# Retention and pooling mixer, then an eight-head product-key expert layer

A Trainium2 kernel in raw Bass, and a series of changes to it. Each change is traced through the code, then its result is given.

The sync engine streams weight tiles into a four-slot ring; the scalar engine makes a rounded high part and the vector engine the remainder, and the tensor engine sums three products per tile into `bank`. After the mixer and its output projection, the query scores are reduced on the vector engine to sixteen experts per head and token. For the low half of the expert dot products, the sync engine loads `peer_u_low` into `t_ring`, the tensor engine multiplies each key's two halves with `h2_t`, and the scalar engine copies each result from `bank` to `plane`. Expert rows for the upper half land in `g_ring` and are reduced on the vector engine, while one-hot matmuls pick the low results out of `plane`. Semaphores, several with starting credits, order the rings: `t_free` and `low_full` count finished halves, `t_landed` counts loads, and `low_copied` counts copies.

## The inputs

The reference program's inputs, by name, type and shape:

~~~text
x: float32 [1, 256, 2048]
norm1_w: float32 [1, 2048]
w_in: float32 [1, 2048, 11264]
w_ret_o: float32 [1, 2048, 2048]
w_pool_lin: float32 [1, 4, 256, 256]
pool_scale: float32 [1, 1024]
w_pool_o: float32 [1, 1024, 2048]
w_out: float32 [1, 2048, 2048]
norm2_w: float32 [1, 2048]
peer_w_q: float32 [1, 2048, 2048]
peer_sub_keys: float32 [1, 2, 128, 128]
peer_u: float32 [1, 16384, 2048]
peer_v: float32 [1, 16384, 2048]
final_norm_w: float32 [2048]
~~~

## The kernel

This version passes the check below. Parts that the changes do not touch are left out, as marked.

~~~python
from contextlib import ExitStack
import numpy as np
import concourse.bass as bass
from concourse import mybir
F32 = mybir.dt.float32
F32R = mybir.dt.float32r
BF16 = mybir.dt.bfloat16
U32 = mybir.dt.uint32
ALU = mybir.AluOpType
ACT = mybir.ActivationFunctionType
AX_X = mybir.AxisListType.X
P = 128
D = 2048
SEQ = 256
NB = SEQ // P
KC = D // P
HEADS, DK, DV = 8, 128, 256
Q_DIM, V_DIM = HEADS * DK, HEADS * DV
POOL_WINDOWS = (2, 4, 8, 16)
POOL_GROUPS, POOL_DIM = len(POOL_WINDOWS), 1024
POOL_GDIM = POOL_DIM // POOL_GROUPS
POOL_KC = POOL_DIM // P
PEER_HEADS, NKEYS, TOPK = 8, 128, 16
EPS = 1e-6
ROPE_BASE = 10000.0
NEG = -3.0e38
SLAB = 1024
HALF = 512
BANKS = NB * (SLAB // HALF)
# ... lines 30 to 33 left out
MIX_COLS = GATE0
MIX_SLABS = MIX_COLS // SLAB
GATE_SLABS = 2 * D // SLAB
D_SLABS = D // SLAB
S_MIX = 0
S_GATE = S_MIX + MIX_SLABS
S_RET = S_GATE + GATE_SLABS
S_POOL = S_RET + D_SLABS
S_OUT = S_POOL + D_SLABS
S_Q = S_OUT + D_SLABS
S_END = S_Q + D_SLABS
def first_tile(slab):
    short = min(max(slab - S_POOL, 0), D_SLABS)
    return slab * KC - short * (KC - POOL_KC)
TILES = first_tile(S_END)
W_RING = 4
LEAD = W_RING - 1
G_RING = 4
T_RING = 8
T_LAST = T_RING // 2
E_RING = 4
UNITS = NB * PEER_HEADS
HEADS_PER_SLAB = SLAB // (2 * NKEYS)
HALF_D = D // 2
LOW_KC = HALF_D // P
GROUP = 4
GROUPS = SEQ // GROUP
PICK_GROUPS = 1
PICK_UNITS = GROUPS // (TOPK * PICK_GROUPS)
UNIT_TOKENS = SEQ // PICK_UNITS
SPREAD_UNITS = GROUPS // TOPK
SCORE_KEYS = UNITS * 2 * NKEYS // SEQ
ROOM_KEYS = NKEYS - SCORE_KEYS - NB * SLAB // SEQ - T_LAST * HALF // SEQ
def constants():
    half = DK // 2
    inv_freq = (ROPE_BASE ** (-np.arange(half, dtype=np.float32) / half)).astype(np.float32)
    ang = np.arange(SEQ, dtype=np.float32)[:, None] * inv_freq[None, :]
    rope = np.stack([np.cos(ang), np.sin(ang)], 1).astype(np.float32)
    log_g = np.log(1.0 - 2.0 ** (-5.0 - np.arange(HEADS, dtype=np.float64)))
    diff = np.arange(SEQ)[None, :] - np.arange(P)[:, None]
    decay = np.where(diff[:, None] >= 0, np.exp(log_g[None, :, None] * np.maximum(diff, 0)[:, None]), 0.0)
    decay = decay * DK ** -0.5
    mask = decay.astype(np.float32)
    band = np.zeros((NB, P, POOL_GROUPS, SEQ), np.float32)
    for g, w in enumerate(POOL_WINDOWS):
        for t in range(SEQ):
            lo = max(0, t - w + 1)
            for s in range(lo, t + 1):
                band[s // P, s % P, g, t] = 1.0 / (t + 1 - lo) - (1.0 if s == t else 0.0)
    band = np.ascontiguousarray(band.transpose(1, 2, 0, 3))
    return {
        "rope": rope,
        "mask": mask.reshape(P, -1),
        "band": band.reshape(P, -1),
        "ident": np.eye(P, dtype=np.float32),
        "iota": np.tile(np.arange(NKEYS, dtype=np.float32), (P, 1)),
    }
def build(nc, a, out):
    with ExitStack() as ctx:
        def sb(name, shape, dt=F32):
            return ctx.enter_context(nc.sbuf_tensor(name, shape, dt))
        def sem(name):
            return ctx.enter_context(nc.semaphore(name))
# ... lines 97 to 136 left out
        probs = probs_picks[:, 0:768].rearrange("p (r t) -> p r t", r=2)
        first_hot = probs_picks[:, :].rearrange("p (m n k) -> p m n k", m=2, n=GROUP)
        second_hot = qk_tmp[:, :].rearrange("p (m t) -> p m t", m=2)
        pick_int = probs_picks[:, 0:3 * SEQ].bitcast(U32).rearrange("p (n t) -> p n t", n=3)
        expert_f = probs_picks[:, 3 * SEQ:4 * SEQ]
        low_dots = probs_picks[:, 2 * SEQ:3 * SEQ]
        h2_t = final_w[:, :].rearrange("p (k t) -> p k t", k=LOW_KC)
        with ExitStack() as lay:
            def first(name, shape, dt=F32):
                return lay.enter_context(nc.sbuf_tensor(name, shape, dt))
            act_hi = first("act_hi", [P, KC, SEQ], F32R)
            act_lo = first("act_lo", [P, KC, SEQ], F32R)
            pact_hi = first("pact_hi", [P, POOL_KC, SEQ], F32R)
            pact_lo = first("pact_lo", [P, POOL_KC, SEQ], F32R)
            w_hi = first("w_hi", [P, W_RING, SLAB], F32R)
            w_lo = first("w_lo", [P, W_RING, SLAB], F32R)
            w_raw = first("w_raw", [P, W_RING, SLAB])
            rows = first("rows", [P, NB, MIX_COLS])
            w_lin = first("w_lin", [P, POOL_GROUPS, 2, POOL_GDIM])
        with ExitStack() as lay:
            lay.enter_context(nc.sbuf_tensor("under_tables", [P, 2 * KC * SEQ], F32))
            mask = lay.enter_context(nc.sbuf_tensor("mask_sb", [P, HEADS, SEQ], F32))
            band = lay.enter_context(nc.sbuf_tensor("band_sb", [P, POOL_GROUPS, NB, SEQ], F32))
        with ExitStack() as lay:
            lay.enter_context(nc.sbuf_tensor("under_t_extra", [P, ROOM_KEYS * SEQ], F32))
            t_extra = lay.enter_context(nc.sbuf_tensor("t_extra", [P, T_RING - T_LAST, HALF], F32))
            q_rows = lay.enter_context(nc.sbuf_tensor("q_rows", [P, NB, SLAB], F32))
            scores = lay.enter_context(nc.sbuf_tensor("scores", [P, D_SLABS, NB, SLAB], F32))
        plane = sb("plane", [P, NKEYS, SEQ])
        h2 = sb("h2", [P, NB, D])
        v_room = sb("v_room", [P, G_RING, HALF_D])
        e_ring = h2[:, :, :].rearrange("p b (r c) -> p (b r) c", r=2)
        t_ring = [h2[:, r // 2, (r % 2) * HALF:(r % 2 + 1) * HALF] for r in range(T_LAST)]
        t_ring += [t_extra[:, r, :] for r in range(T_RING - T_LAST)]
        g_ring = v_room[:, :, :]
        h_rows = rows[:, :, 0:D]
        norm1 = rows[:, 0, D:2 * D]
        norm2 = v_room[:, 2:4, :].rearrange("p r c -> p (r c)")
        junk = v_room[:, 0:2, :].rearrange("p r c -> p (r c)")
        pooled = rows[:, 0, 0:2 * SLAB].rearrange("p (k t) -> p k t", k=POOL_KC)
        rope_tmp = rows[:, 0, G0:G0 + 2 * SLAB]
        bank = ctx.enter_context(nc.psum_tensor("bank", [P, BANKS, HALF], F32))
        misc = ctx.enter_context(nc.psum_tensor("misc", [P, 4, HALF], F32))
        x_landed = sem("x_landed")
        norm1_landed = sem("norm1_landed")
        const_landed = sem("const_landed")
# ... lines 183 to 260 left out
        AHEAD = TOPK
# ... lines 262 to 270 left out
        CONSTS = 16 * len(const_loads)
        class Steps:
            def __init__(self, eng, semaphore, base=0, apart=None):
                self.eng, self.sem, self.base, self.n, self.apart = eng, semaphore, base, 0, apart
            def __call__(self, ins):
                self.n += 1
                ins.then_inc(self.sem, 1)
                self.eng.wait_ge(self.sem, self.base + self.n)
                if self.apart is not None:
                    self.eng.sem_inc(self.apart, 1)
        block = ctx.enter_context(nc.Block())
        @block.sync
        def _(sp):
            sp.dma_start(x_sb[:, :, :], a["x"].rearrange("(t p) d -> p t d", p=P)).then_inc(x_landed, 16)
            sp.dma_start(norm1, a["norm1_w"].rearrange("(o d) -> o d", o=1).to_broadcast([P, D])).then_inc(norm1_landed, 16)
            def slab_tiles(w, col, t0, kc):
                for k in range(kc):
                    if not (isinstance(t0, int) and t0 + k < W_RING):
                        sp.wait_ge(tile_lo, t0 + (k + 1 - W_RING))
                    sp.dma_start(w_raw[:, k % W_RING, :], w[k * P:(k + 1) * P, bass.ds(col, SLAB)])\
                        .then_inc(tile_landed[k % W_RING], 16)
            sp.dma_start(ident[:, :], a["ident"]).then_inc(x_landed, 16)
            slab_tiles(a["w_in"], 0, 0, KC)
            for dst, src in const_loads:
                sp.dma_start(dst, src).then_inc(const_landed, 16)
            with sp.Fori(1, MIX_SLABS + GATE_SLABS) as j:
                slab_tiles(a["w_in"], j * SLAB, j * KC, KC)
            with sp.Fori(0, D_SLABS) as j:
                slab_tiles(a["w_ret_o"], j * SLAB, first_tile(S_RET) + j * KC, KC)
            sp.wait_ge(lin_full, POOL_GROUPS)
            sp.dma_start(norm2, a["norm2_w"].rearrange("(o d) -> o d", o=1).to_broadcast([P, D])).then_inc(norm2_landed, 16)
            with sp.Fori(0, D_SLABS) as j:
                slab_tiles(a["w_pool_o"], j * SLAB, first_tile(S_POOL) + j * POOL_KC, POOL_KC)
            with sp.Fori(0, D_SLABS) as j:
                slab_tiles(a["w_out"], j * SLAB, first_tile(S_OUT) + j * KC, KC)
            with sp.Fori(0, D_SLABS) as j:
                slab_tiles(a["peer_w_q"], j * SLAB, first_tile(S_Q) + j * KC, KC)
            sp.wait_ge(turned, 32)
            for first, last, ring in ((0, ROOM_KEYS, T_RING), (ROOM_KEYS, NKEYS, T_LAST)):
                with sp.Fori(first // BANKS, last // BANKS) as i:
                    for n in range(BANKS):
                        for s in range(2):
                            sp.wait_ge((t_free, low_full)[s], BANKS * i + (n + 1 + (T_RING - ring) // 2))
                            r = (2 * n + s) % ring
                            sp.dma_start(t_ring[r], a["peer_u_low"][:, bass.ds((BANKS * i + n) * SLAB + s * HALF, HALF)])\
                                .then_inc(t_landed[r], 16)
            sp.wait_ge(low_full, BANKS + NKEYS)
            sp.dma_start(final_w[:, :], a["final_norm_w"].rearrange("(o d) -> o d", o=1).to_broadcast([P, D])).then_inc(final_landed, 16)
            sp.wait_ge(g_free, AHEAD + G_RING + UNITS * TOPK)
            with sp.Fori(0, NKEYS // E_RING) as i:
                for r in range(E_RING):
                    sp.wait_ge(e_free, i * E_RING + r + 1)
                    sp.dma_start(e_ring[:, r, :], a["peer_v"][bass.ds((i * E_RING + r) * P, P), 0:HALF_D])\
                        .then_inc(e_landed[r], 16)
            for b in range(NB):
                sp.wait_ge(final_ready, b + 1)
                sp.dma_start(out[b * P:(b + 1) * P, :], h2[:, b, :]).then_inc(stored, 16)
            sp.wait_ge(stored, 16 * NB)
        @block.tensor
        def _(pe):
            pe.sem_inc(split_free, W_RING)
            pe.sem_inc(e_free, E_RING)
            pe.sem_inc(hot_free, 2)
            pe.sem_inc(t_free, BANKS)
            pe.sem_inc(low_full, BANKS)
            pe.sem_inc(picked_full, 2)
            def slab(s, t0, kc, hi, lo):
                for k in range(kc):
                    r = k % W_RING
                    pe.wait_ge(tile_lo, t0 + k + 1)
                    for t in range(NB):
                        for h in range(2):
                            b = 2 * t + h
                            if k == 0:
                                pe.wait_ge(bank_free, 4 * s + b + 1)
                            o = bank[:, b, :]
                            rh, rl = w_hi[:, r, h * HALF:(h + 1) * HALF], w_lo[:, r, h * HALF:(h + 1) * HALF]
                            lh, ll = hi[:, k, t * P:(t + 1) * P], lo[:, k, t * P:(t + 1) * P]
                            pe.matmul(o, lh, rh, start=(k == 0), stop=False)
                            pe.matmul(o, lh, rl, start=False, stop=False)
                            m = pe.matmul(o, ll, rh, start=False, stop=(k == kc - 1))
                            if k == kc - 1:
                                m.then_inc(bank_full, 1)
                    (pe.drain() if k == kc - 1 else m).then_inc(split_free, 1)
            def turn(stage, src, ready):
                for f in range(8):
                    j, t, h = f // 4, (f // 2) % 2, f % 2
                    for s, n in ready(f):
                        pe.wait_ge(s, n)
                    if stage or f >= 4:
                        pe.wait_ge(turned_lo, 8 * stage + f - 3)
                    for c in range(4):
                        col = j * SLAB + h * HALF + c * P
                        m = pe.transpose(misc[:, f % 4, c * P:(c + 1) * P], src[:, t, col:col + P], ident[:, :])
                    m.then_inc(turned, 1)
# ... lines 366 to 446 left out
                    m.then_inc(q_turned, 1)
                pe.wait_ge(q_lo, 4 * (j + 1))
                for t in range(NB):
                    for c in range(8):
                        o = misc[:, 2 * t + c // 4, (c % 4) * P:(c % 4 + 1) * P]
                        lh, ll = pact_hi[:, c, t * P:(t + 1) * P], pact_lo[:, c, t * P:(t + 1) * P]
                        rh, rl = keys_hi[:, c % 2, :], keys_lo[:, c % 2, :]
                        pe.matmul(o, lh, rh, start=True, stop=False)
                        pe.matmul(o, lh, rl, start=False, stop=False)
                        m = pe.matmul(o, ll, rh, start=False, stop=True)
                    m.then_inc(key_scores, 1)
            pe.wait_ge(bank_free, 4 * S_END + BANKS)
            for first, last, ring in ((0, ROOM_KEYS, T_RING), (ROOM_KEYS, NKEYS, T_LAST)):
                with pe.Fori(first // BANKS, last // BANKS) as i:
                    for n in range(BANKS):
                        pe.wait_ge(low_copied, i * BANKS + n + 1)
                        for s in range(2):
                            r = (2 * n + s) % ring
                            per_round = 2 * BANKS // ring
                            before = first // BANKS * (1 - per_round)
                            pe.wait_ge(t_landed[r], (i * per_round + (before + (2 * n + s) // ring + 1)) * 16)
                            for k in range(LOW_KC // 2):
                                m = pe.matmul(bank[:, n, 0:SEQ], t_ring[r][:, k * P:(k + 1) * P], h2_t[:, s * LOW_KC // 2 + k, :],
                                              start=(s == 0 and k == 0), stop=(s == 1 and k == LOW_KC // 2 - 1))
                            m.then_inc((t_free, low_full)[s], 1)
            pe.wait_ge(experts_flat, 1)
            pe.wait_ge(low_copied, BANKS + NKEYS)
            for b in range(NB):
                m = pe.transpose(bank[:, 0, b * P:(b + 1) * P], expert_f[:, b * P:(b + 1) * P], ident[:, :])
            m.then_inc(experts_turned, 1)
            def turn_keys(g, m):
                pe.wait_ge(keys_copied, g + 1)
                pe.wait_ge(second_ready, g + 1)
                for n in range(GROUP):
                    i = pe.matmul(misc[:, m, n * P:(n + 1) * P], second_bf[:, m, n * P:(n + 1) * P], ident_bf[:, :],
                                  start=True, stop=True)
                i.then_inc(hot_free, 1)
            def pick_rows(g, m):
                pe.wait_ge(keys_copied, g + 3)
                pe.wait_ge(picked_read, g + 1)
                for n in range(GROUP):
                    i = pe.matmul(misc[:, 2 + m, n * P:(n + 1) * P], keys_t[:, m, n * P:(n + 1) * P],
                                  plane[:, :, bass.ds(g * GROUP + n, 1)].rearrange("p k o -> p (k o)"), start=True, stop=True)
                i.then_inc(picked_full, 1)
            pe.wait_ge(scores_copied, NB * D_SLABS)
            pe.wait_ge(ident_ready, 1)
            turn_keys(0, 0)
            with pe.Fori(0, GROUPS // 2 - 1) as i:
                for m in range(2):
                    turn_keys(2 * i + (m + 1), 1 - m)
# ... lines 497 to 509 left out
            with pe.Fori(0, GROUPS // 4) as i:
                for q in range(4):
                    pe.wait_ge(spread_copied, i * 4 + q + 1)
                    pe.wait_ge(second_ready, i * 4 + (GROUPS + q + 1))
                    pe.wait_ge(first_ready, i * 4 + q + 1)
                    for n in range(GROUP):
                        m = pe.matmul(misc[:, q, n * P:(n + 1) * P], second_hot[:, q % 2, n * P:(n + 1) * P],
                                      first_hot[:, q % 2, n, :], start=True, stop=True)
                    m.then_inc(hot_free, 1)
            pe.wait_ge(zeros_ready, 1)
            pe.wait_ge(weights_ready, 1)
# ... lines 521 to 536 left out
        def _(act):
# ... lines 538 to 542 left out
            def tiles(t0, k0, n):
                for k in range(k0, k0 + n):
                    r = k % W_RING
                    act.wait_ge(split_free, t0 + k + 1)
                    act.wait_ge(tile_landed[r], landed(t0, k))
                    act.activation(w_hi[:, r, :], w_raw[:, r, :], ACT.Copy).then_inc(tile_hi, 1)
            def landed(t0, k):
                return t0 * (16 // W_RING) + 16 * (k // W_RING + 1)
            def turned_high(stage):
                for f in range(8):
                    n = 8 * stage + f + 1
                    j, t, h = f // 4, (f // 2) % 2, f % 2
                    c = (j * SLAB + h * HALF) // P
                    act.wait_ge(turned, n)
                    if stage == 3 and j == 0:
                        act.activation(h2_t[:, c:c + 4, t * P:(t + 1) * P],
                                       misc[:, f % 4, :].rearrange("p (c t) -> p c t", c=4), ACT.Copy)
                    act.activation(act_hi[:, c:c + 4, t * P:(t + 1) * P],
                                   misc[:, f % 4, :].rearrange("p (c t) -> p c t", c=4), ACT.Copy).then_inc(turned_hi, 1)
            def squares(n0):
                for t in range(NB):
                    step(act.activation(junk, x_sb[:, t, :], ACT.Square, accum_out=norm_a[:, t:t + 1]))
                act.sem_inc(squares_done, 1)
                act.wait_ge(norm_step, n0)
                act.activation(norm_c[:, 0:NB], norm_b[:, 0:NB], ACT.Sqrt).then_inc(root_done, 1)
            act.wait_ge(x_landed, 32)
            squares(1)
            act.activation(ident_bf[:, :], ident[:, :], ACT.Copy).then_inc(ident_ready, 1)
            tiles(0, 0, LEAD)
            turned_high(0)
# ... lines 573 to 581 left out
            for i in range(HEADS + 2):
# ... lines 583 to 588 left out
                if i >= 2:
                    h = i - 2
                    act.wait_ge(y_full, h + 1)
                    act.activation(rows[:, :, V0 + h * DV:V0 + (h + 1) * DV],
                                   misc[:, 3, :].rearrange("p (t c) -> p t c", t=NB), ACT.Copy).then_inc(y_copied, 1)
            for f in range(POOL_GROUPS):
                act.wait_ge(pooled_full, f + 1)
# ... lines 596 to 606 left out
            act.activation(norm_c[:, :], norm_b[:, :], ACT.Sqrt).then_inc(root_done, 1)
            act.activation(keys_hi[:, :, :], keys_raw, ACT.Copy).then_inc(keys_hi_done, 1)
            for first, last in ((0, V0 // SLAB), (V0 // SLAB, GATE_SLABS)):
                if first:
# ... lines 611 to 628 left out
            def q_copy(j):
                for b in range(BANKS):
                    act.wait_ge(bank_full, 4 * (S_Q + j) + b + 1)
                    act.activation(q_rows[:, b // 2, (b % 2) * HALF:(b % 2 + 1) * HALF], bank[:, b, :], ACT.Copy)\
                        .then_inc(bank_free, 1)
                for f in range(4):
                    t, g = f // 2, f % 2
                    act.wait_ge(q_turned, 4 * j + f + 1)
                    act.activation(pact_hi[:, 4 * g:4 * g + 4, t * P:(t + 1) * P],
                                   misc[:, f, :].rearrange("p (c t) -> p c t", c=4), ACT.Copy).then_inc(q_hi, 1)
                for t in range(NB):
                    act.wait_ge(key_scores, NB * j + t + 1)
                    act.activation(scores[:, j, t, :], misc[:, 2 * t:2 * t + 2, :].rearrange("p b c -> p (b c)"), ACT.Copy)\
                        .then_inc(scores_copied, 1)
            tiles(first_tile(S_Q), LEAD, KC)
            q_copy(0)
            tiles(first_tile(S_Q + 1), LEAD, KC - LEAD)
            q_copy(1)
            for first, last in ((0, NKEYS - SCORE_KEYS), (NKEYS - SCORE_KEYS, NKEYS)):
                if first:
                    act.wait_ge(topk_done, UNITS)
                    act.activation(gate[:, :, :], gate[:, :, :], ACT.Exp).then_inc(exp_done, 1)
                with act.Fori(first // BANKS, last // BANKS) as i:
                    for n in range(BANKS):
                        act.wait_ge(low_full, i * BANKS + (n + 1 + BANKS))
                        act.activation(plane[:, bass.ds(i * BANKS + n, 1), :].rearrange("p o t -> p (o t)"),
                                       bank[:, n, 0:SEQ], ACT.Copy).then_inc(low_copied, 1)
            def second_keys(rows_of, g, m, base, n_steps):
                act.wait_ge(hot_free, g + (base + 1))
                for n in range(GROUP):
                    i = act.activation(rows_of[:, m, n * P:(n + 1) * P], iota[:, :], ACT.Abs,
                                       bias=pick[:, 1, bass.ds(g * GROUP + n, 1)])
                i.then_inc(act_step, 1)
                act.wait_ge(act_step, g + (n_steps + base + 1))
                act.activation(rows_of[:, m, :], rows_of[:, m, :], ACT.Relu, bias=1.0, scale=-1.0).then_inc(second_ready, 1)
            def keys_copy(g, m):
                act.wait_ge(hot_free, g + 3)
                act.wait_ge(picked_full, g + 1)
                act.activation(keys_t[:, m, :], misc[:, m, :], ACT.Copy).then_inc(keys_copied, 1)
            act.wait_ge(picks_ready, 1)
            second_keys(second_bf, 0, 0, 0, step.n)
            with act.Fori(0, GROUPS // 2 - 1) as i:
                for m in range(2):
                    second_keys(second_bf, 2 * i + (m + 1), 1 - m, 0, step.n)
                    keys_copy(2 * i + m, m)
            second_keys(second_bf, GROUPS - 1, 1, 0, step.n)
            keys_copy(GROUPS - 2, 0)
            keys_copy(GROUPS - 1, 1)
            act.wait_ge(picked_full, 2 + GROUPS)
            second_keys(second_hot, 0, 0, GROUPS, step.n)
            act.wait_ge(dots_whole, 1)
            act.activation(weight[:, :, :], dots[:, :, :], ACT.Gelu).then_inc(gelu_done, 1)
            def spread_out(g, q):
                act.wait_ge(hot_free, g + (GROUPS + 3))
                act.activation(plane[:, :, bass.ds(g * GROUP, GROUP)], misc[:, q, :].rearrange("p (t k) -> p k t", t=GROUP),
                               ACT.Copy).then_inc(spread_copied, 1)
            with act.Fori(0, GROUPS // 4 - 1) as i:
                for q in range(4):
                    second_keys(second_hot, 4 * i + (q + 1), (q + 1) % 2, GROUPS, step.n)
                    spread_out(4 * i + q, q)
            for g in range(GROUPS - 4, GROUPS):
                if g + 1 < GROUPS:
                    second_keys(second_hot, g + 1, (g + 1) % 2, GROUPS, step.n)
                spread_out(g, g % 4)
            step.n += 2 * GROUPS
            act.wait_ge(spread_copied, 4 + GROUPS)
            with act.Fori(0, NKEYS // E_RING) as i:
                for r in range(E_RING):
                    act.wait_ge(e_free, i * E_RING + r + 1)
                    act.activation(staged[:, r, :], plane[:, bass.ds(i * E_RING + r, 1), :].rearrange("p o t -> p (o t)"),
                                   ACT.Copy).then_inc(staged_ready, 1)
            for b in range(NB):
                act.wait_ge(resid_ready, b + 1)
                step(act.activation(junk, x_sb[:, b, :], ACT.Square, accum_out=norm_a[:, b:b + 1]))
                act.sem_inc(squares_done, 1)
            act.wait_ge(norm_step, 4)
            act.activation(norm_c[:, 0:NB], norm_b[:, 0:NB], ACT.Sqrt).then_inc(root_done, 1)
        @block.vector
        def _(dve):
            dve.sem_inc(g_free, AHEAD + G_RING)
            dve.sem_inc(picked_read, 2)
            step = Steps(dve, dve_step)
            def tiles(t0, k0, n):
                for k in range(k0, k0 + n):
                    r = k % W_RING
                    dve.wait_ge(tile_hi, t0 + k + 1)
                    dve.tensor_tensor(w_lo[:, r, :], w_raw[:, r, :], w_hi[:, r, :].bitcast(F32), ALU.subtract)\
                        .then_inc(tile_lo, 1)
            def turned_low(stage):
                for f in range(8):
                    n = 8 * stage + f + 1
                    j, t, h = f // 4, (f // 2) % 2, f % 2
                    c = (j * SLAB + h * HALF) // P
                    dve.wait_ge(turned_hi, n)
                    dve.tensor_tensor(act_lo[:, c:c + 4, t * P:(t + 1) * P],
                                      misc[:, f % 4, :].rearrange("p (c t) -> p c t", c=4),
                                      act_hi[:, c:c + 4, t * P:(t + 1) * P].bitcast(F32), ALU.subtract)\
                        .then_inc(turned_lo, 1)
            def inverse_root(n, width):
                dve.sem_inc(norm_step, 1)
                dve.wait_ge(root_done, n)
                a_, b_, c_ = norm_a[:, 0:width], norm_b[:, 0:width], norm_c[:, 0:width]
                step(dve.reciprocal(a_, c_))
                step(dve.tensor_tensor(c_, a_, a_, ALU.mult))
                step(dve.tensor_tensor(c_, c_, b_, ALU.mult))
                step(dve.tensor_scalar(c_, c_, -0.5, 1.5, ALU.mult, ALU.add))
                step(dve.tensor_tensor(a_, a_, c_, ALU.mult))
            def norm_factor(n, n_squares):
                dve.wait_ge(squares_done, n_squares)
                step(dve.tensor_scalar(norm_b[:, 0:NB], norm_a[:, 0:NB], 1.0 / D, EPS, ALU.mult, ALU.add))
                inverse_root(n, NB)
# ... lines 740 to 786 left out
            with dve.Fori(0, D_SLABS) as j:
                tiles(j * KC + first_tile(S_RET), LEAD, KC)
                for b in range(BANKS):
                    dve.wait_ge(bank_full, 4 * j + (4 * S_RET + b + 1))
                    g = rows[:, b // 2, bass.ds(j * SLAB + (b % 2) * HALF, HALF)]
                    dve.tensor_tensor(g, g, bank[:, b, :], ALU.mult).then_inc(bank_free, 1)
            with dve.Fori(0, D_SLABS) as j:
                tiles(j * POOL_KC + first_tile(S_POOL), LEAD, POOL_KC)
                for b in range(BANKS):
                    dve.wait_ge(bank_full, 4 * j + (4 * S_POOL + b + 1))
                    g = rows[:, b // 2, bass.ds(j * SLAB + (D + (b % 2) * HALF), HALF)]
                    dve.tensor_tensor(g, g, bank[:, b, :], ALU.mult).then_inc(bank_free, 1)
            turned_low(2)
            with dve.Fori(0, D_SLABS) as j:
                tiles(j * KC + first_tile(S_OUT), LEAD, KC)
                for b in range(BANKS):
                    dve.wait_ge(bank_full, 4 * j + (4 * S_OUT + b + 1))
                    g = x_sb[:, b // 2, bass.ds(j * SLAB + (b % 2) * HALF, HALF)]
                    dve.tensor_tensor(g, g, bank[:, b, :], ALU.add).then_inc(bank_free, 1)
            norm_factor(3, 2)
            dve.wait_ge(norm2_landed, 16)
# ... lines 808 to 812 left out
            def q_low(j):
                for f in range(4):
                    t, g = f // 2, f % 2
                    dve.wait_ge(q_hi, 4 * j + f + 1)
                    dve.tensor_tensor(pact_lo[:, 4 * g:4 * g + 4, t * P:(t + 1) * P],
                                      misc[:, f, :].rearrange("p (c t) -> p c t", c=4),
                                      pact_hi[:, 4 * g:4 * g + 4, t * P:(t + 1) * P].bitcast(F32), ALU.subtract)\
                        .then_inc(q_lo, 1)
# ... lines 821 to 835 left out
            def top_experts(u):
                b, j, h = u // PEER_HEADS, (u % PEER_HEADS) // HEADS_PER_SLAB, u % HEADS_PER_SLAB
                st = step
                dve.wait_ge(scores_copied, NB * j + b + 1)
                s = scores[:, j, b, h * 2 * NKEYS:(h + 1) * 2 * NKEYS]
                two_rounds(st, [(s[:, p * NKEYS:(p + 1) * NKEYS], top_val[:, p, :], top_idx[:, p, :]) for p in range(2)],
                           [tmp_a[:, p * NKEYS:(p + 1) * NKEYS] for p in range(2)])
                grid = [P, TOPK, TOPK]
                cand = tmp_b[:, 0:TOPK * TOPK]
                st(dve.tensor_tensor(cand.rearrange("p (a b) -> p a b", a=TOPK),
                                     top_val[:, 0, :].unsqueeze(2).to_broadcast(grid),
                                     top_val[:, 1, :].unsqueeze(1).to_broadcast(grid), ALU.add))
                two_rounds(st, [(cand, best[:, :], best_pos[:, :])], [tmp_a[:, 0:TOPK * TOPK]])
                dve.tensor_scalar(gate[:, u, :], best[:, :], best[:, 0:1], None, ALU.subtract)
                dve.tensor_single_scalar(pos_ab[:, 0, :], best_pos[:, :], 4, ALU.logical_shift_right)
                st(dve.tensor_single_scalar(pos_ab[:, 1, :], best_pos[:, :], TOPK - 1, ALU.bitwise_and))
                hits = tmp_a[:, :].rearrange("p (h k j) -> p h k j", h=2, k=TOPK)
                for p in range(2):
                    m = dve.tensor_tensor(hits[:, p, :, :], pos_ab[:, p, :].unsqueeze(2).to_broadcast(grid),
                                          iota[:, 0:TOPK].unsqueeze(1).to_broadcast(grid), ALU.is_equal)
                st(m)
                for p in range(2):
                    m = dve.tensor_tensor(hits[:, p, :, :], hits[:, p, :, :],
                                          top_idx[:, p, :].unsqueeze(1).to_broadcast(grid), ALU.mult)
                st(m)
                st(dve.tensor_reduce(expert_ab[:, :, :], hits, AX_X, ALU.add))
                dve.scalar_tensor_tensor(expert[:, u, :], expert_ab[:, 0, :], float(NKEYS), expert_ab[:, 1, :],
                                         ALU.mult, ALU.add).then_inc(topk_done, 1)
            def dot_product(u, m, b, k, first=False):
                r = k % G_RING
                dve.wait_ge(g_landed[r], u * (16 * TOPK // G_RING) + 16 * (k // G_RING + 1))
                dve.tensor_tensor_reduce(out=g_ring[:, r, :], in0=g_ring[:, r, :], in1=h2[:, b, HALF_D:D], scale=1.0,
                                         scalar=0.0, op0=ALU.mult, op1=ALU.add,
                                         accum_out=dots_now[:, m, k:k + 1]).then_inc(g_free, 1)
                if k == 0 and not first:
                    dve.wait_ge(g_free, u * TOPK + (AHEAD + G_RING))
                    dve.tensor_copy(dots[:, bass.ds(u - 1, 1), :].rearrange("p u k -> p (u k)"), dots_now[:, 1 - m, :])
            tiles(first_tile(S_Q), LEAD, KC)
            q_low(0)
            top_experts(0)
            found = 1
            left = list(range(LEAD, KC))
            for u in range(PEER_HEADS):
                for k in range(TOPK):
                    dot_product(u, u % 2, 0, k, u == 0)
                    if left:
                        tiles(first_tile(S_Q + 1), left.pop(0), 1)
                    if (u, k) == (1, 0):
                        q_low(1)
                    if found < UNITS and k in (4, 12):
                        top_experts(found)
                        found += 1
            while found < UNITS:
                top_experts(found)
                found += 1
            dve.wait_ge(topk_done, UNITS)
            step(dve.tensor_copy(expert_f, expert[:, :, :].rearrange("p u k -> p (u k)")))
            dve.sem_inc(experts_flat, 1)
            with dve.Fori(PEER_HEADS // 2, (UNITS - PICK_UNITS) // 2) as i:
                for m in range(2):
                    for k in range(TOPK):
                        dot_product(2 * i + m, m, 1, k)
            dve.wait_ge(exp_done, 1)
            step(dve.tensor_reduce(gate_sum[:, 0, :], gate[:, :, :], AX_X, ALU.add))
            step(dve.reciprocal(gate_sum[:, 1, :], gate_sum[:, 0, :]))
            step(dve.tensor_tensor(gate[:, :, :], gate[:, :, :], gate_sum[:, 1, :].unsqueeze(2).to_broadcast([P, UNITS, TOPK]),
                                   ALU.mult))
            dve.wait_ge(experts_turned, 1)
            step(dve.tensor_copy(pick_int[:, 0, :], bank[:, 0, 0:SEQ]))
            dve.tensor_single_scalar(pick_int[:, 1, :], pick_int[:, 0, :], 7, ALU.logical_shift_right)
            step(dve.tensor_single_scalar(pick_int[:, 2, :], pick_int[:, 0, :], NKEYS - 1, ALU.bitwise_and))
            dve.tensor_single_scalar(pick[:, 1, :], pick_int[:, 2, :], -1.0, ALU.mult)
            step(dve.tensor_copy(pick[:, 0, :], pick_int[:, 1, :]))
            dve.sem_inc(picks_ready, 1)
            for v in range(PICK_UNITS):
                step(dve.tensor_copy(first_now[:, :], pick[:, 0, v * UNIT_TOKENS:(v + 1) * UNIT_TOKENS]))
                for k in range(TOPK):
                    dot_product(v + UNITS - PICK_UNITS, v % 2, 1, k)
                    for g in range(k * PICK_GROUPS, (k + 1) * PICK_GROUPS):
                        dve.wait_ge(picked_full, v * TOPK * PICK_GROUPS + g + 3)
                        for t in range(g * GROUP, (g + 1) * GROUP):
                            row = misc[:, 2 + g % 2, (t % GROUP) * P:(t % GROUP + 1) * P]
                            m = dve.scalar_tensor_tensor(row, iota[:, :], first_now[:, t:t + 1], row, ALU.is_equal, ALU.mult,
                                                         accum_out=low_now[:, t:t + 1])
                        m.then_inc(picked_read, 1)
                dve.wait_ge(picked_read, (v + 1) * TOPK * PICK_GROUPS + 2)
                dve.tensor_copy(low_dots[:, v * UNIT_TOKENS:(v + 1) * UNIT_TOKENS], low_now[:, :]).then_inc(low_summed, 1)
            dve.wait_ge(dots_turned, 1)
            dve.wait_ge(g_free, AHEAD + G_RING + UNITS * TOPK)
            step(dve.tensor_copy(dots[:, UNITS - 1, :], dots_now[:, (UNITS - 1) % 2, :]))
            dots_flat = dots[:, :, :].rearrange("p u k -> p (u k)")
            dve.tensor_tensor(dots_flat, dots_flat, bank[:, 1, 0:SEQ], ALU.add).then_inc(dots_whole, 1)
            dve.wait_ge(gelu_done, 1)
            step(dve.tensor_tensor(weight[:, :, :], weight[:, :, :], gate[:, :, :], ALU.mult))
            dve.sem_inc(weighted, 1)
            dve.wait_ge(weights_turned, 1)
            dve.tensor_copy(pick[:, 2, :], bank[:, 2, 0:SEQ]).then_inc(weights_ready, 1)
            dve.wait_ge(weights_ready, 1)
            def add_row(u, b, k):
                r = k % G_RING
                acc = x_sb[:, b, HALF_D:D]
                dve.wait_ge(g_landed[r], (u + UNITS) * (16 * TOPK // G_RING) + 16 * (k // G_RING + 1))
                dve.wait_ge(g_free, (u + UNITS) * TOPK + (AHEAD + G_RING + k))
                dve.scalar_tensor_tensor(acc, g_ring[:, r, :], weight[:, bass.ds(u, 1), k:k + 1].rearrange("p u k -> p (u k)"),
                                         acc, ALU.mult, ALU.add).then_inc(g_free, 1)
            with dve.Fori(0, SPREAD_UNITS) as u:
                for k in range(TOPK):
                    g = u * TOPK + k
                    dve.wait_ge(hot_free, g + (GROUPS + 1))
                    for n in range(GROUP):
                        key, w = [pick[:, c, bass.ds(g * GROUP + n, 1)] for c in (0, 2)]
# ... lines 947 to 954 left out
            dve.wait_ge(final_landed, 16)
            dve.wait_ge(g_free, AHEAD + G_RING + 2 * UNITS * TOPK)
            for b in range(NB):
                step(dve.tensor_tensor(x_sb[:, b, 0:D // 2], x_sb[:, b, 0:D // 2],
# ... lines 959 to 965 left out
        def _(pool):
# ... lines 967 to 996 left out
            def unit(table, u, m, e, wait_found):
# ... lines 998 to 1001 left out
                pool.sem_inc(pool_passed, 1)
                pool.tensor_copy(idx[:, m, :], expert[:, bass.ds(e, 1), :].rearrange("p u k -> p (u k)")).then_inc(idx_copied, 1)
                pool.wait_ge(idx_copied, u + 1)
                pool.sem_inc(pool_passed, 1)
# ... lines 1006 to 1020 left out
def kernel(x, norm1_w, w_in, w_ret_o, w_pool_lin, pool_scale, w_pool_o, w_out, norm2_w, peer_w_q,
# ... lines 1022 to 1036 left out
    for name, value in host.items():
        value = np.ascontiguousarray(value)
        arrays[f"in_{name}"] = value
        aps[name] = nc.dram_tensor(f"in_{name}", value.shape, mybir.dt.from_np(value.dtype), kind="ExternalInput").ap()
    out = nc.dram_tensor("out_dram", (SEQ, D), F32, kind="ExternalOutput").ap()
# ... lines 1042 to 1045 left out
~~~

## The check

Each version is built for the chip and then run in the instruction-level simulator with its race detector on. The run must end, and the outputs must be finite and agree with the reference within bounds. A version can fail by a data race (a PSUM bank conflict among them), a semaphore race, a deadlock, NaN or inf, wrong values, a read of memory that it has not written, or a refusal by the build. The simulator fills memory that was never written with NaN and refuses most reads of bytes that still belong to an earlier tile.

## Change 1, to the kernel above

~~~diff
--- before.py
+++ after.py
@@ -331,8 +331,8 @@
             pe.sem_inc(split_free, W_RING)
             pe.sem_inc(e_free, E_RING)
             pe.sem_inc(hot_free, 2)
-            pe.sem_inc(t_free, BANKS)
-            pe.sem_inc(low_full, BANKS)
+            pe.sem_inc(t_free, 2)
+            pe.sem_inc(low_full, 2)
             pe.sem_inc(picked_full, 2)
             def slab(s, t0, kc, hi, lo):
                 for k in range(kc):
~~~

The change lowers the starting credit that the tensor engine gives `t_free` and `low_full` from `BANKS` to 2. Two things are to be checked: whether the sync engine's waits on `t_free` and `low_full` admit each load into `t_ring` once that slot's previous reader has finished, and whether every wait on `low_full` that includes `BANKS` can be met, and only after the product it guards is complete.

With `k = 4 * i + n`, the sync engine's first loop (`ring` 8, keys 0 to 95) waits for `k + 1`. `t_free` now holds 2 plus the finished first halves, so the load of key k follows keys 0 to k-2. Its slot last held key k-4, so these loads are safe.

The second loop (`ring` 4) adds `(T_RING - ring) // 2` = 2 and waits for `k + 3`. Against a credit of 2 that takes `k + 1` finished halves, key k's own included. Key 96 asks `t_free` for 99, and keys 0 to 95 bring it to 98. The tensor engine waits on `t_landed[0]` for `(24 * 2 - 24 + 1) * 16` = 400, while 24 loads gave 384. The load waits for the matmul and the matmul for the load.

The scalar engine's copy of key k waits for `low_full` at `k + 5`, after its product is complete. At 98 it stops before key 94, so `Exp` and `exp_done` never come and the vector engine parks. The final waits for 132 also exceed 2 + 128 = 130, but key 96 is met first.

Verdict: it deadlocks.

Result: the version deadlocked.

~~~text
DeadlockException: Deadlock detected!
simulate(): machine quiescent with 40 timeline(s) still parked — deadlock:
  core 0 I-3109: parked on DeviceAcquire { device: Engine { engine: PE, component: WAIT_STAGE }, role: OTHER, parts: DeviceParts { mask: 65535, mode: 0 } }
  core 0 I-3109: parked on SemWait { wait: SyncWait { sync_type: semaphore, id: 152, ant_name: Some("t_landed0"), wait_mode: sem_ge_reg, wait_value: None, wait_reg: Some("PE_tmp_3106") }, receive_overhead_ns: 29 }
  core 0 I-3110: parked on DeviceAcquire { device: Engine { engine: PE, component: WAIT_STAGE }, role: OTHER, parts: DeviceParts { mask: 65535, mode: 0 } }
  core 0 I-3111: parked on DeviceAcquire { device: Engine { engine: PE, component: WAIT_STAGE }, role: OTHER, parts: DeviceParts { mask: 65535, mode: 0 } }
[cut]
~~~

## Change 2, to the kernel above

~~~diff
--- before.py
+++ after.py
@@ -49,8 +49,7 @@
 W_RING = 4
 LEAD = W_RING - 1
 G_RING = 4
-T_RING = 8
-T_LAST = T_RING // 2
+T_RING = 4
 E_RING = 4
 UNITS = NB * PEER_HEADS
 HEADS_PER_SLAB = SLAB // (2 * NKEYS)
@@ -63,7 +62,6 @@
 UNIT_TOKENS = SEQ // PICK_UNITS
 SPREAD_UNITS = GROUPS // TOPK
 SCORE_KEYS = UNITS * 2 * NKEYS // SEQ
-ROOM_KEYS = NKEYS - SCORE_KEYS - NB * SLAB // SEQ - T_LAST * HALF // SEQ
 def constants():
     half = DK // 2
     inv_freq = (ROPE_BASE ** (-np.arange(half, dtype=np.float32) / half)).astype(np.float32)
@@ -158,16 +156,14 @@
             mask = lay.enter_context(nc.sbuf_tensor("mask_sb", [P, HEADS, SEQ], F32))
             band = lay.enter_context(nc.sbuf_tensor("band_sb", [P, POOL_GROUPS, NB, SEQ], F32))
         with ExitStack() as lay:
-            lay.enter_context(nc.sbuf_tensor("under_t_extra", [P, ROOM_KEYS * SEQ], F32))
-            t_extra = lay.enter_context(nc.sbuf_tensor("t_extra", [P, T_RING - T_LAST, HALF], F32))
+            lay.enter_context(nc.sbuf_tensor("under_q_rows", [P, (NKEYS - SCORE_KEYS - NB * SLAB // SEQ) * SEQ], F32))
             q_rows = lay.enter_context(nc.sbuf_tensor("q_rows", [P, NB, SLAB], F32))
             scores = lay.enter_context(nc.sbuf_tensor("scores", [P, D_SLABS, NB, SLAB], F32))
         plane = sb("plane", [P, NKEYS, SEQ])
         h2 = sb("h2", [P, NB, D])
         v_room = sb("v_room", [P, G_RING, HALF_D])
         e_ring = h2[:, :, :].rearrange("p b (r c) -> p (b r) c", r=2)
-        t_ring = [h2[:, r // 2, (r % 2) * HALF:(r % 2 + 1) * HALF] for r in range(T_LAST)]
-        t_ring += [t_extra[:, r, :] for r in range(T_RING - T_LAST)]
+        t_ring = [h2[:, r // 2, (r % 2) * HALF:(r % 2 + 1) * HALF] for r in range(T_RING)]
         g_ring = v_room[:, :, :]
         h_rows = rows[:, :, 0:D]
         norm1 = rows[:, 0, D:2 * D]
@@ -306,15 +302,13 @@
             with sp.Fori(0, D_SLABS) as j:
                 slab_tiles(a["peer_w_q"], j * SLAB, first_tile(S_Q) + j * KC, KC)
             sp.wait_ge(turned, 32)
-            for first, last, ring in ((0, ROOM_KEYS, T_RING), (ROOM_KEYS, NKEYS, T_LAST)):
-                with sp.Fori(first // BANKS, last // BANKS) as i:
-                    for n in range(BANKS):
-                        for s in range(2):
-                            sp.wait_ge((t_free, low_full)[s], BANKS * i + (n + 1 + (T_RING - ring) // 2))
-                            r = (2 * n + s) % ring
-                            sp.dma_start(t_ring[r], a["peer_u_low"][:, bass.ds((BANKS * i + n) * SLAB + s * HALF, HALF)])\
-                                .then_inc(t_landed[r], 16)
-            sp.wait_ge(low_full, BANKS + NKEYS)
+            with sp.Fori(0, NKEYS // 2) as i:
+                for n in range(2):
+                    for s in range(2):
+                        sp.wait_ge((t_free, low_full)[s], 2 * i + (n + 1))
+                        sp.dma_start(t_ring[2 * n + s], a["peer_u_low"][:, bass.ds((2 * i + n) * SLAB + s * HALF, HALF)])\
+                            .then_inc(t_landed[2 * n + s], 16)
+            sp.wait_ge(low_full, 2 + NKEYS)
             sp.dma_start(final_w[:, :], a["final_norm_w"].rearrange("(o d) -> o d", o=1).to_broadcast([P, D])).then_inc(final_landed, 16)
             sp.wait_ge(g_free, AHEAD + G_RING + UNITS * TOPK)
             with sp.Fori(0, NKEYS // E_RING) as i:
@@ -331,8 +325,8 @@
             pe.sem_inc(split_free, W_RING)
             pe.sem_inc(e_free, E_RING)
             pe.sem_inc(hot_free, 2)
-            pe.sem_inc(t_free, BANKS)
-            pe.sem_inc(low_full, BANKS)
+            pe.sem_inc(t_free, 2)
+            pe.sem_inc(low_full, 2)
             pe.sem_inc(picked_full, 2)
             def slab(s, t0, kc, hi, lo):
                 for k in range(kc):
@@ -456,19 +450,16 @@
                         m = pe.matmul(o, ll, rh, start=False, stop=True)
                     m.then_inc(key_scores, 1)
             pe.wait_ge(bank_free, 4 * S_END + BANKS)
-            for first, last, ring in ((0, ROOM_KEYS, T_RING), (ROOM_KEYS, NKEYS, T_LAST)):
-                with pe.Fori(first // BANKS, last // BANKS) as i:
-                    for n in range(BANKS):
-                        pe.wait_ge(low_copied, i * BANKS + n + 1)
-                        for s in range(2):
-                            r = (2 * n + s) % ring
-                            per_round = 2 * BANKS // ring
-                            before = first // BANKS * (1 - per_round)
-                            pe.wait_ge(t_landed[r], (i * per_round + (before + (2 * n + s) // ring + 1)) * 16)
-                            for k in range(LOW_KC // 2):
-                                m = pe.matmul(bank[:, n, 0:SEQ], t_ring[r][:, k * P:(k + 1) * P], h2_t[:, s * LOW_KC // 2 + k, :],
-                                              start=(s == 0 and k == 0), stop=(s == 1 and k == LOW_KC // 2 - 1))
-                            m.then_inc((t_free, low_full)[s], 1)
+            with pe.Fori(0, NKEYS // BANKS) as i:
+                for n in range(BANKS):
+                    pe.wait_ge(low_copied, i * BANKS + n + 1)
+                    for s in range(2):
+                        r = 2 * (n % 2) + s
+                        pe.wait_ge(t_landed[r], i * (16 * BANKS // 2) + 16 * (n // 2 + 1))
+                        for k in range(LOW_KC // 2):
+                            m = pe.matmul(bank[:, n, 0:SEQ], t_ring[r][:, k * P:(k + 1) * P], h2_t[:, s * LOW_KC // 2 + k, :],
+                                          start=(s == 0 and k == 0), stop=(s == 1 and k == LOW_KC // 2 - 1))
+                        m.then_inc((t_free, low_full)[s], 1)
             pe.wait_ge(experts_flat, 1)
             pe.wait_ge(low_copied, BANKS + NKEYS)
             for b in range(NB):
@@ -650,7 +641,7 @@
                     act.activation(gate[:, :, :], gate[:, :, :], ACT.Exp).then_inc(exp_done, 1)
                 with act.Fori(first // BANKS, last // BANKS) as i:
                     for n in range(BANKS):
-                        act.wait_ge(low_full, i * BANKS + (n + 1 + BANKS))
+                        act.wait_ge(low_full, i * BANKS + (n + 3))
                         act.activation(plane[:, bass.ds(i * BANKS + n, 1), :].rearrange("p o t -> p (o t)"),
                                        bank[:, n, 0:SEQ], ACT.Copy).then_inc(low_copied, 1)
             def second_keys(rows_of, g, m, base, n_steps):
~~~

The change cuts `t_ring` to the four slots in `h2`, drops `t_extra`, merges the two-phase key loops of the sync and tensor engines into one each, and starts `t_free` and `low_full` at 2. Two things are to be checked: whether each `t_ring` slot is refilled only after its last matmul and read only after its own `t_landed` count, and whether the scalar engine's `low_full` threshold releases each `bank` copy exactly when that key's product is complete.

The sync engine loads key `k = 2 * i + n` into `t_ring[2 * n + s]` after a count of `k + 1`. `t_free` and `low_full` hold 2 plus the finished first or second halves, so that count means keys 0 to k-2 are read, and the slot last held key k-2. The increment sits on the half's last matmul; the Trainium skill's TensorE page says matmuls complete in program order. The tensor engine reads `r = 2 * (n % 2) + s`, the same parity, after `i * 32 + 16 * (n // 2 + 1)`, which is 16 times `k // 2 + 1`, that slot's own load. Key 5 waits for 48, its third.

The scalar engine waits for `low_full` at `k + 3`: 2 credits plus k + 1 finished keys, raised on the matmul with `stop` set. Key 127 asks for 130, and `sp.wait_ge(low_full, 2 + NKEYS)` asks the same; 2 + 128 meets both. `under_q_rows` spans 104 keys, as 96 plus `t_extra`'s 8 did, so `q_rows` and `scores` keep their places under `plane`.

Verdict: it passes the check.

Result: the version passed the check.

## Change 3, on top of change 2

This one passes the check and is taken as given; later changes start from it.

~~~diff
--- before.py
+++ after.py
@@ -57,7 +57,7 @@
 LOW_KC = HALF_D // P
 GROUP = 4
 GROUPS = SEQ // GROUP
-PICK_GROUPS = 1
+PICK_GROUPS = 2
 PICK_UNITS = GROUPS // (TOPK * PICK_GROUPS)
 UNIT_TOKENS = SEQ // PICK_UNITS
 SPREAD_UNITS = GROUPS // TOPK
~~~

## Change 4, on top of change 3

~~~diff
--- before.py
+++ after.py
@@ -641,7 +641,7 @@
                     act.activation(gate[:, :, :], gate[:, :, :], ACT.Exp).then_inc(exp_done, 1)
                 with act.Fori(first // BANKS, last // BANKS) as i:
                     for n in range(BANKS):
-                        act.wait_ge(low_full, i * BANKS + (n + 3))
+                        act.wait_ge(low_full, i * BANKS + (n + 1 + BANKS))
                         act.activation(plane[:, bass.ds(i * BANKS + n, 1), :].rearrange("p o t -> p (o t)"),
                                        bank[:, n, 0:SEQ], ACT.Copy).then_inc(low_copied, 1)
             def second_keys(rows_of, g, m, base, n_steps):
~~~

The change raises the `low_full` count that the scalar engine awaits before copying each key's product from `bank` to `plane`, from `n + 3` to `n + 1 + BANKS` past the loop base. Two things are to be checked: whether the tensor engine can keep advancing on `low_copied` while each copy waits for that count, and whether `low_full` reaches the count awaited for every key, including the last ones.

Key j on the tensor engine waits for `low_copied` at `j + 1`. Its later wait for `BANKS + NKEYS` = 132 is met in the version it starts from by 128 copies, and key 4, which reuses key 0's slot of `bank`, waits for 5 there, so `low_copied` begins with 4 credits. Key j therefore needs the copy of key j-4. That copy now waits for `low_full` at `j + 1`, which is 2 credits plus j-1 products, keys 0 to j-2. These precede key j, so the tensor engine advances through key 127.

`low_full` starts at `pe.sem_inc(low_full, 2)` and gains one per key, so it ends at 130. The copy of key k asks for `k + 5`. Key 125 asks for 130 and passes; key 126, at `i` = 31 and `n` = 2, asks for 124 + 2 + 1 + 4 = 131, and no matmul is left to raise it.

The scalar engine stops there with `low_copied` at 4 + 126 = 130. The tensor engine waits for 132 before it turns `expert_f`, so `experts_turned` stays 0. The vector engine waits on that, never reaches units 14 and 15, and `g_free` stops at 20 + 14 * 16 = 244. The sync engine, waiting for 276, is parked too.

Verdict: it deadlocks.

Result: the version deadlocked.

~~~text
DeadlockException: Deadlock detected!
simulate(): machine quiescent with 14 timeline(s) still parked — deadlock:
  The program has branches, so an instruction said to be still to come may never run.
  Core 0: ACT is stuck at I-9309 (FusedRegOps, just before kernel.py:645): low_full (Sem162) is 130 and must be >= 131. Everything found on this core that adds to it has run; PE I-2994 (Matmult, kernel.py:460) is the last in program order.
  Core 0: SP is stuck at I-753 (RegisterMove, just after kernel.py:312): g_free (Sem160) is 244 and must be >= 276. DVE I-9655 (ISA, kernel.py:858) would add 1, but comes 9 instructions after I-6661, where DVE is stuck; 79 more instructions would add to it.
  Core 0
~~~
